# A change to a kernel

A Trainium2 kernel in raw Bass. Each change is traced through the code before it is run; then its result is given, and at the end why.

## The inputs

From the reference program:

~~~python
D_MODEL = 2048
BATCH = 1
SEQ = 256
DEPTH = 1
BRANCH_WIDTH = 1024
N_BRANCH = 3
GLA_HEADS = 4
GLA_DK = 128
GLA_DV = 256
GLA_RANK = 16
GLA_TAU = 16.0
GLA_CHUNK = 64
SWA_Q_HEADS = 16
SWA_KV_HEADS = 2
SWA_HEAD_DIM = 64
SWA_WINDOW = 128
MOBA_HEADS = 8
MOBA_HEAD_DIM = 128
MOBA_BLOCK = 256
MOBA_TOPK = 3
MOBA_Q_CHUNK = 16
DEEPNORM_ALPHA = (2 * DEPTH) ** 0.25
DEEPNORM_BETA = (8 * DEPTH) ** -0.25
LN_EPS = 1e-5
RMS_EPS = 1e-6
IN_SPLITS = (
    GLA_HEADS * GLA_DK, GLA_HEADS * GLA_DK, GLA_HEADS * GLA_DV, GLA_RANK, BRANCH_WIDTH,
    SWA_Q_HEADS * SWA_HEAD_DIM, SWA_KV_HEADS * SWA_HEAD_DIM, SWA_KV_HEADS * SWA_HEAD_DIM, BRANCH_WIDTH,
    MOBA_HEADS * MOBA_HEAD_DIM, MOBA_HEADS * MOBA_HEAD_DIM, MOBA_HEADS * MOBA_HEAD_DIM, BRANCH_WIDTH,
    N_BRANCH * D_MODEL,
)
VALUE_SEGMENTS = (2, 7, 11)
D_IN = sum(IN_SPLITS)
_first_inputs = first_inputs
_narrow_inputs = first_inputs
MIX_WIDTH = D_MODEL
CONV_CH = MIX_WIDTH // 2
CONV_GROUPS = 8
CHUNK = 64
def setup_inputs(seed=0):
    out = dict(first_inputs(seed))
    for name, value in second_inputs(seed + 1).items():
        if name != "x":
            out[name + "_2"] = value
    for name, value in third_inputs(seed + 2).items():
        if name != "x":
            out[name + "_3"] = value
    return out
def setup_inputs(seed=0):
    import zlib
    import numpy as np
    out = dict(_drawn_inputs(seed))
    spreads = {}
    factors = {'swa_sinks': 3.647, 'b_i_3': 6.288}
    for name, (base, spread) in spreads.items():
        noise = np.random.default_rng([zlib.crc32(name.encode()), seed]).standard_normal(out[name].shape)
        drawn = base * np.exp(spread * noise) if base else spread * noise
        out[name] = __import__('jax').numpy.asarray(drawn.astype(out[name].dtype))
    for name, factor in factors.items():
        out[name] = (out[name] * factor).astype(out[name].dtype)
    return out
~~~

## The kernel

This version passes the check below. Parts that the changes do not touch are left out, as marked.

~~~python
import math
from contextlib import ExitStack, contextmanager
import concourse.bass as bass
from concourse import mybir
import numpy as np
F32 = mybir.dt.float32
F32R = mybir.dt.float32r
I32 = mybir.dt.int32
ALU = mybir.AluOpType
ACT = mybir.ActivationFunctionType
AX = mybir.AxisListType.X
ds = bass.ds
P = 128
S = 256
D = 2048
KT = D // P
CH = 2
TW = 512
RING = 4
# ... lines 20 to 25 left out
BW = 1024
# ... lines 27 to 33 left out
C_CG = C_CV + 1024
C_MG = C_CG + BW
CONV_W, SHORT_W, GD_H = 31, 4, 8
# ... lines 37 to 48 left out
C_VC = C_QC + 1024
TOPK = 64
D_FF3 = 8192
SHRINK = 2.0 ** -40
LARGE = 1.0e20
# ... lines 54 to 61 stand in the diff
R_ALL = 64
MERGE = KT // CH + BW // P // CH
WIDTHS = {"bkv": 2 * P, "ba": 16, "va": 384, "vm": 384, "om": 384}
W_KIF = 64 + 8 + 12
MIXED = (0, 1, 2, 6, 7, 3, 4, 5)
class Count:
    def __init__(self):
        self.n, self.i, self.per = {}, None, {}
    def now(self, sem, k=0):
        v = self.n.get(sem, 0)
        self.n[sem] = v + k
        return v if self.i is None else v + self.i * self.per[sem]
    def next(self, sem, k=1):
        self.now(sem, k)
        return self.now(sem)
    @contextmanager
    def loop(self, eng, times, per):
        start = {s: self.n.get(s, 0) for s in per}
        with eng.Fori(0, times) as i:
            self.i, self.per = i, per
            yield i
        self.i, self.per = None, {}
        for s, k in per.items():
            assert self.n.get(s, 0) == start[s] + k, (s, self.n.get(s, 0) - start[s], k)
            self.n[s] = start[s] + times * k
class Section:
    def __init__(self, n, chunks, first, tiles, u0):
        self.n, self.chunks, self.first, self.tiles, self.u0 = n, chunks, first, tuple(tiles), u0
    def more(self, it):
# ... lines 91 to 96 left out
def plan_weights():
# ... lines 98 to 104 left out
    tiles, plan, widths, landed, u0 = [0, 0], {}, [], [], 0
    for name, n in order:
        chunks = {"down2": D_FF2 // P // CH, "down3": D_FF3 // P // CH}.get(name, KT // CH)
        plan[name] = Section(n, chunks, len(widths), tiles, u0)
        total = n * (chunks + BW // P // CH) if name == "merge" else n * chunks
        for c in range(total):
            widths.append(WIDTHS.get(name, TW))
            before = landed[-RING] if len(landed) >= RING else 0
            landed.append(before + 16)
        if name == "merge":
            tiles = [t + n for t in tiles]
        else:
            tiles[u0] += (n + 1) // 2
            tiles[1 - u0] += n // 2
            u0 = (u0 + n) % 2
    return plan, widths, landed
def tiles_of(eng, sec, unroll=False, opens=False):
    n, a, b = sec.n, sec.u0, 1 - sec.u0
    pairs = n // 2
    alone = pairs if unroll else min(1, pairs) if opens else 0
    if pairs - alone == 1:
        alone = pairs
    for i in range(alone):
        yield 2 * i, a, i
        yield 2 * i + 1, b, i
    if alone < pairs:
        with eng.Fori(alone, pairs) as i:
            yield 2 * i, a, i
            yield 2 * i + 1, b, i
    if n % 2:
        yield n - 1, a, pairs
def build(nc, I, out):
    plan, widths, landed = plan_weights()
    ctx = ExitStack()
    with ctx:
        free = [-(-nc.sbuf_base // 32) * 32]
        def sb(name, shape, dt=F32, at=None):
            if at is None:
                at = free[0]
                free[0] += -(-4 * int(np.prod(shape[1:])) // 32) * 32
            return nc.alloc_sbuf_tensor_at(name, shape, dt, offset=at)
        def sem(name):
            return ctx.enter_context(nc.semaphore(name))
# ... lines 148 to 151 left out
        x_hi = sb("x_hi", [P, KT, S], F32R)
        x_lo = sb("x_lo", [P, KT, S], F32R)
# ... lines 154 to 158 left out
        ln_gb = sb("ln_gb", [P, 2, D])
        ln_r = sb("ln_r", [P, 2 * D], F32R, ln_at)
# ... lines 161 to 166 left out
        y1_hi, y1_lo = rounded("y1_hi", 10240, 24, S), rounded("y1_lo", 0, 24, S)
        m_hi, m_lo = rounded("m_hi", 16384, KT, S), rounded("m_lo", 6144, KT, S)
        y_hi, y_lo = rounded("y_hi", 4096, KT, S), rounded("y_lo", 0, KT, S)
        h_hi, h_lo = rounded("h_hi", 16384, RING, CH, S), rounded("h_lo", 18432, RING, CH, S)
        ident_r = sb("ident_r", [P, P], F32R)
        ident = ident_r[:].bitcast(F32)
        ones = sb("ones", [P, P])
        upper = sb("upper", [P, S])
        causal = sb("causal", [P, 384])
        band = sb("band", [P, 384])
        causalT = sb("causalT", [P, 384])
# ... lines 178 to 184 stand in the diff
        alr_w = arena[:, 4096:4096 + KT * G_RANK].rearrange("p (k c) -> p k c", c=G_RANK)
        alr_hi, alr_lo = rounded("alr_hi", 4352, KT, G_RANK), rounded("alr_lo", 4608, KT, G_RANK)
        ps = ctx.enter_context(nc.psum_tensor("ps", [P, 8, 512], F32))
        def area(at, *shape, of=arena):
            n = int(np.prod(shape))
            assert at + n <= ARENA, (at, shape)
            v = of[:, at:at + n]
            if len(shape) == 2:
                v = v.rearrange("p (a b) -> p a b", b=shape[1])
            elif len(shape) == 3:
                v = v.rearrange("p (a b c) -> p a b c", b=shape[1], c=shape[2])
            return v
# ... lines 197 to 215 left out
        tile_done = [sem(f"tile_done{u}") for u in range(2)]
        tile_free = [sem(f"tile_free{u}") for u in range(2)]
        x_landed = [sem(f"x_landed{c}") for c in range(4)]
        par_landed, ln_landed = sem("par_landed"), sem("ln_landed")
        out_written = sem("out_written")
        iotas, consts, ident_ready = sem("iotas"), sem("consts"), sem("ident_ready")
        dve_order, act_order, pool_order = sem("dve_order"), sem("act_order"), sem("pool_order")
        table_ready, tableT_ready, table_zeroed = sem("table_ready"), sem("tableT_ready"), sem("table_zeroed")
# ... lines 224 to 226 left out
        stage_over = sem("stage_over")
# ... lines 228 to 236 left out
            "pre_ready", "log_ready", "forget_ready", "forget_mm", "bias_mm", "bias_out"))
        conv3_done, silu3_done, idx_mm, idx_used = (sem(k) for k in (
            "conv3_done", "silu3_done", "idx_mm", "idx_used"))
        cut_ready, sq3_ready, sums_ready, std3_ready, scale_ready, spread_ready, spread_used = (sem(k) for k in (
# ... lines 241 to 246 stand in the diff
        sq_ready, ss_ready, root_ready = sem("sq_ready"), sem("ss_ready"), sem("root_ready")
        mm_ready, mm_used, vec_ready, act_ready = sem("mm_ready"), sem("mm_used"), sem("vec_ready"), sem("act_ready")
        fac_ready, fac_used = sem("fac_ready"), sem("fac_used")
        lam_landed, hid_ready = sem("lam_landed"), sem("hid_ready")
        conv_ready, silu_done, wide_order = sem("conv_ready"), sem("silu_done"), sem("wide_order")
# ... lines 252 to 260 stand in the diff
        a_sq, a_rn = area(13312, 8, S), area(15360, 4, S)
        a_at = ln_gb[:, 0, 0:4 * 384].rearrange("p (h n) -> p h n", h=4)
        s_q, s_kd, s_v = area(17408, 8, S), area(19456, 2, S), area(20224, 2, P)
        s_kT, s_vT = area(2560, S), area(2816, S, of=arena_r)
# ... lines 265 to 320 left out
        mcw = small[:, 384:432].rearrange("p (k c) -> p k c", k=SHORT_W)
        nar_ba = area(16624, S)
        table = area(0, 1024)
        row = "(k p) c -> p k c"
        params = [
            (table[R_DWW:R_DWW + CONV_W, :], I["conv_dw_w_2"]),
            (table[R_DWB:R_DWB + 1, :], I["conv_dw_b_2"]),
# ... lines 328 to 334 stand in the diff
            (table[R_GLAG:R_GLAG + 1, 0:256], I["gla_norm_g"]),
            (table[R_GLAG:R_GLAG + 1, T_GDNW * P:(T_GDNW + 1) * P], I["gdn_norm_w_2"]),
            (table[R_CM:R_CM + 8, 0:768], I["conv_m_3"].rearrange("k (a c) -> (k a) c", c=768)),
            (gwu, I["gla_w_up"]),
            (alr_w, I["w_in"][:, C_ALR:C_ALR + G_RANK].rearrange("(k p) c -> p k c", p=P)),
            (sinks, I["swa_sinks"].to_broadcast([P, 16])),
            (gdnA, I["gdn_A_log_2"].to_broadcast([P, 8])),
            (gdndt, I["gdn_dt_bias_2"].to_broadcast([P, 8])),
# ... lines 343 to 370 left out
        def _(sp):
            n = Count()
            def held(v):
                return v if isinstance(v, int) else sp.snap(v)
            def load(g, more, pieces):
                if g >= RING:
                    sp.wait_ge(lo_ready[g % RING], g // RING + more)
# ... lines 378 to 392 left out
            def parameters(c):
                if c == RING:
                    sp.wait_ge(table_zeroed, 1)
                if c < RING:
                    return
                for dst, src in params[5 * (c - RING):5 * (c - RING) + 5]:
                    sp.dma_start(dst, src).then_inc(par_landed, 16)
# ... lines 400 to 403 left out
            w = I["w_in"]
# ... lines 405 to 407 left out
            piece_loads("bkv", w, [(C_BK, 2 * P)])
            tile_loads("cqk", w, C_CQ)
            tile_loads("cv", w, C_CV)
            tile_loads("ag", w, C_AG)
# ... lines 412 to 427 stand in the diff
            tile_loads("cgate", w, 1024)
            tile_loads("qkv", w, C_QKV2)
            tile_loads("z", w, C_Z2)
            piece_loads("ba", w, [(C_BA2, 16)])
            tile_loads("wout2", I["w_out_2"], 0)
            tile_loads("gu", I["w_gate_up_2"], 0, second=D_FF2)
            tile_loads("down2", I["w_down_2"], 0)
            w = I["w_in_3"]
# ... lines 436 to 449 left out
            for c in range(4):
                sp.wait_ge(x_cols, 4 * 4 + c + 1)
                sp.dma_start(out.rearrange("(t p) c -> p t c", p=P)[:, :, c * TW:(c + 1) * TW],
                             xtok[:, :, c * TW:(c + 1) * TW]).then_inc(out_written, 16)
            sp.wait_ge(out_written, 4 * 16)
# ... lines 455 to 459 left out
        def _(pool):
# ... lines 461 to 463 left out
            pool.memset(table[:], 0.0).then_inc(table_zeroed, 1)
# ... lines 465 to 467 left out
        def _(pe):
# ... lines 469 to 473 left out
            def chunk(g, more):
                pe.wait_ge(lo_ready[g % RING], g // RING + 1 + more)
            def tile(kind, u, g, more, chunks, src, width, opens=None, side=None):
                for c in range(chunks):
                    s = (g + c) % RING
                    if opens is not None:
                        normed, base = opens
                        if c in (2, 4):
                            transpose_x(range(c + 2, c + 4), normed)
                        pe.wait_ge(xTp_used, base + c + 1)
                    chunk(g + c, more)
                    x = src(c, s)
                    for k in range(CH):
                        for e in range(width // P if kind == "F" else 2):
                            go, end = c == 0 and k == 0, c == chunks - 1 and k == CH - 1
                            if kind == "F":
                                out, go = ps[:, 2 * u + e // 2, (e % 2) * S:(e % 2) * S + S], go and e % 2 == 0
                                end = end and (e % 2 == 1 or e == width // P - 1)
                                wv = [v[:, s, k, e * P:(e + 1) * P] for v in (w_hi, w_lo)]
                                first, last = products(out, wv, [v[:, k, :] for v in x], go, end)
                            else:
                                out = ps[:, 2 * u + e, 0:width]
                                wv = [v[:, s, k, 0:width] for v in (w_hi, w_lo)]
                                first, last = products(out, [v[:, k, e * P:(e + 1) * P] for v in x], wv, go, end)
                            if k == 0 and e == 0 and g + c > 0:
                                first.then_inc(w_used[(g + c - 1) % RING], 1)
                    if c == chunks - 1:
                        last.then_inc(tile_done[u], 1)
                    if side is not None:
                        next(side)
            def stationary(hi, lo, at=0):
                return lambda c, s: [v[:, at + c * CH:at + (c + 1) * CH, :] for v in (hi, lo)]
            def project(name, kind, src=stationary(x_hi, x_lo), width=TW, side=None):
                sec = plan[name]
                for t, u, it in tiles_of(pe, sec, side is not None):
                    pe.wait_ge(tile_free[u], sec.tiles[u] + it)
                    tile(kind, u, sec.chunk(u, 0), sec.more(it), sec.chunks, src, width, side=side)
            def project_opening(name, normed=True, side=None):
                sec, base = plan[name], n.now(xTp_used)
                transpose_x(range(4), normed)
                for t, u, it in tiles_of(pe, sec, side is not None, opens=True):
                    first = isinstance(t, int) and t == 0
                    pe.wait_ge(tile_free[u], sec.tiles[u] + it)
                    tile("F", u, sec.chunk(u, 0), sec.more(it), sec.chunks, stationary(x_hi, x_lo), TW,
                         (normed, base) if first else None, None if first else side)
            def in_parts(parts):
                n.now(y_part, 5)
                def src(c, s):
# ... lines 522 to 524 left out
            def project_pieces(name, ops, side=None):
# ... lines 526 to 529 left out
                pe.wait_ge(tile_free[u], sec.tiles[u])
                for c in range(sec.chunks):
# ... lines 532 to 549 left out
                    if c == sec.chunks - 1:
                        last.then_inc(tile_done[u], 1)
# ... lines 552 to 559 left out
            def transpose_x(groups, normed):
                for g in groups:
# ... lines 562 to 565 left out
                    pe.wait_ge(xTp_used, max(0, n.now(xTp_used, 1) - 3))
# ... lines 567 to 624 left out
            def inputs_of(A):
                if A.kind == "swa":
                    pe.wait_ge(root_ready, n.next(root_ready, 2))
                    pe.wait_ge(tile_free[plan["bkv"].u0], plan["bkv"].taken(0)[1])
# ... lines 629 to 705 left out
            def spread_scales(k, src, heads, at):
                pe.wait_ge(sq3_ready, k + 1)
                pe.wait_ge(o_used, n.now(o_used))
# ... lines 709 to 799 left out
            hidden = lambda c, s: (h_hi[:, s], h_lo[:, s])
# ... lines 801 to 803 left out
            pe.wait_ge(xTp_used, n.now(xTp_used))
# ... lines 805 to 815 left out
            project("av", "T", side=side)
            project("bq", "F", side=side)
            project_pieces("bkv", [("F", 0, P, 0, 0), ("F", P, P, 0, S)], side)
            project("cqk", "F", side=side)
            project("cv", "T", side=side)
            project("ag", "F", side=side)
# ... lines 822 to 837 stand in the diff
            project_opening("cval")
            project("cgate", "F")
            project("qkv", "F")
            project("z", "F")
            def channel_sums(b, src):
                pe.wait_ge(conv_ready, n.next(conv_ready))
                for t in range(8):
                    last = pe.matmul(ps[:, b, 0:S], ones[:], src[:, t, :], start=(t == 0), stop=(t == 7))
                last.then_inc(mm_ready, 1)
            project_pieces("ba", [("F", 0, 16, 0, 0)])
# ... lines 848 to 928 left out
            def mixed(c, s):
                pe.wait_ge(y_part, n.now(y_part) + (2, 3, 5, 5, 5, 5, 6, 6)[c])
# ... lines 931 to 937 left out
        def _(act):
            n = Count()
            def link(ins):
                ins.then_inc(act_order, 1)
                act.wait_ge(act_order, n.next(act_order))
# ... lines 943 to 945 left out
            def split(g, more=0, rows=None):
                s, width = g % RING, TW
                if isinstance(more, int):
                    g, more = g + more * RING, 0
                    if g >= len(widths):
                        return
                    width = widths[g]
                act.wait_ge(w_landed[s], landed[g] + more * 16)
                if g >= RING:
                    act.wait_ge(w_used[s], g // RING + more)
# ... lines 956 to 959 left out
            def splits(sec, u, it, hidden=False, before=None, side=None, every=1):
                for c in range(AHEAD, AHEAD + sec.chunks):
                    if before is not None:
                        before(c - AHEAD)
                    split(sec.chunk(u, c), sec.more(it), c % sec.chunks * CH if hidden else None)
                    if side is not None and (c - AHEAD) % every == every - 1:
                        next(side)
            def pass_by(*names, hidden=False, unroll=False, side=None, every=1):
                for name in names:
                    for t, u, it in tiles_of(act, plan[name], unroll):
                        splits(plan[name], u, it, hidden, side=side, every=every)
            def root_table():
                act.activation(stat[:, 62:63], one, ACT.Sqrt)
            def opening(t, then=None):
                def before(c):
# ... lines 975 to 988 left out
            def load_ln(g, b):
                act.dma_start(ln_gb[:, 0, :], g.to_broadcast([P, D])).then_inc(ln_landed, 16)
                act.dma_start(ln_gb[:, 1, :], b.to_broadcast([P, D])).then_inc(ln_landed, 16)
# ... lines 992 to 1000 left out
            def exp_steps(seq):
# ... lines 1002 to 1006 left out
                for s in range(4 * len(seq) + (8 if late else 6)):
                    g, u = (s - 2) // 4, (s - 2) % 4
                    if u < 2 and 0 <= g < len(seq):
# ... lines 1010 to 1014 left out
                        for t, (c0, c1) in enumerate(((0, P), (P, 384))):
# ... lines 1016 to 1021 left out
                            last = act.activation(A.p[:, u, c0:c1], A.sm[:, u, c0:c1], ACT.Exp,
                                                  bias=nmax[e][:, k:k + 1], **sums)
# ... lines 1024 to 1033 left out
            def third_mixers():
# ... lines 1035 to 1040 left out
                act.activation(t_ef, t_ef, ACT.Ln, bias=one).then_inc(log_ready, 1)
# ... lines 1042 to 1091 left out
            def hi_part3(ready, a, b):
                if ready is not None:
                    act.wait_ge(y3_ready, ready)
                act.activation(y_hi[:, a:b], y3[:, a:b], ACT.Copy).then_inc(y3_hi, 1)
            def first_mixers():
# ... lines 1097 to 1100 left out
                act.activation(a_e[:, 0], a_e[:, 0], ACT.Ln, bias=one).then_inc(gla_act, 1)
# ... lines 1102 to 1125 left out
            def hi_part(p):
# ... lines 1127 to 1129 left out
                act.activation(y1_hi[:, 4 * p:4 * p + 4, :], y1[:, 4 * p:4 * p + 4, :], ACT.Copy).then_inc(y_hi_ready, 1)
# ... lines 1131 to 1136 left out
            def ln_roots():
                act.wait_ge(var_ready, n.next(var_ready))
                act.activation(stat[:, 28:30], stat[:, 26:28], ACT.Sqrt, bias=eps_ln).then_inc(std_ready, 1)
# ... lines 1140 to 1143 left out
            def at_start(t):
                taken = opening(None)
                def before(c):
                    if t == 0:
                        taken(c)
                    elif c == 6:
                        act.wait_ge(par_landed, 16 * len(params))
                        act.activation(alr_hi[:], alr_w, ACT.Copy).then_inc(alr_hi_ready, 1)
# ... lines 1152 to 1159 left out
            for name in ("ag", "bg", "cg"):
                for t, u, it in tiles_of(act, plan[name], True):
                    splits(plan[name], u, it, side=side)
                    act.wait_ge(tile_done[u], plan[name].taken(t)[1])
                    if q >= 2:
                        act.wait_ge(y_gated, q - 1)
                    act.activation(gated[:, q % 2].rearrange("p a s -> p (a s)"),
                                   ps[:, 2 * u:2 * u + 2, :].rearrange("p a s -> p (a s)"), ACT.Silu).then_inc(tile_free[u], 1)
# ... lines 1168 to 1175 stand in the diff
                        if c + AHEAD == sec.chunks - 1:
                            new = g - AHEAD + sec.chunks
                            act.wait_ge(lo_ready[new % RING], new // RING + more)
                            act.dma_start(ring[:, new % RING],
# ... lines 1180 to 1198 stand in the diff
                for t, u, it in tiles_of(act, sec, opens=True):
                    splits(sec, u, it, before=opening(t, then))
                    if u == 0:
                        act.wait_ge(tile_done[0], sec.tiles[0] + it + 1)
                        act.wait_ge(tile_free[1], sec.tiles[1] + it)
                        act.activation(f_sg[:, 0].rearrange("p a s -> p (a s)"),
                                       ps[:, 0:2, :].rearrange("p a s -> p (a s)"), ACT.Silu).then_inc(tile_free[0], 1)
            for t, u, it in tiles_of(act, plan["cval"], True):
# ... lines 1207 to 1209 left out
            before = n.next(vec_ready, 2)
            for t, u, it in tiles_of(act, sec):
                splits(sec, u, it)
                act.wait_ge(tile_done[u], sec.tiles[u] + it + 1)
                act.wait_ge(vec_ready, before - 1 + t)
                act.activation(c_raw[:, u, :, RP:RP + S], ps[:, 2 * u:2 * u + 2, :].rearrange("p a (c s) -> p (a c) s", c=2),
                               ACT.Copy).then_inc(tile_free[u], 1)
            sec = plan["z"]
            for t, u, it in tiles_of(act, sec):
# ... lines 1219 to 1222 left out
                act.wait_ge(tile_done[u], sec.tiles[u] + 1)
                act.activation(c_z[:, 4 * t:4 * t + 4, :].rearrange("p a s -> p (a s)"),
                               ps[:, 2 * u:2 * u + 2, :].rearrange("p a s -> p (a s)"), ACT.Silu).then_inc(tile_free[u], 1)
# ... lines 1226 to 1232 left out
            act.activation(t_e, t_e, ACT.Ln, bias=one).then_inc(act_ready, 1)
            act.wait_ge(mm_ready, n.next(mm_ready, 2))
            act.activation(c_rs, ps[:, 5, 0:S], ACT.Sqrt, bias=eps_ln, scale=1.0 / 1024).then_inc(act_ready, 1)
# ... lines 1236 to 1246 left out
            with n.loop(act, 7, {xp_ready: 4}):
                for g in range(4):
                    act.wait_ge(xp_ready, n.next(xp_ready))
                    act.activation(d_xs[:, 4 * g:4 * g + 4].rearrange("p a b -> p (a b)"), ps[:, g, :],
                                   ACT.Copy).then_inc(xs_ready, 1)
# ... lines 1252 to 1259 left out
            act.wait_ge(tile_free[1], plan["gu"].tiles[1] + plan["gu"].n // 2)
# ... lines 1261 to 1264 left out
            def third_rows():
                for r, name in enumerate(("lam_q1_3", "lam_k1_3", "lam_q2_3", "lam_k2_3")):
                    act.dma_start(lam_rows[:, r], I[name].to_broadcast([P, 64])).then_inc(lam_landed, 16)
                act.wait_ge(kif_landed, 32)
                act.activation(kif_hi[:], kif_w, ACT.Copy).then_inc(kif_hi_ready, 1)
# ... lines 1270 to 1274 left out
            for t, u, it in tiles_of(act, sec, True):
                splits(sec, u, it, side=side)
                act.wait_ge(tile_done[u], sec.taken(t)[1])
                act.activation(e_gate[:, 3 * t:3 * t + 3, :].rearrange("p a s -> p (a s)"),
                               ps[:, 2 * u:2 * u + 2, :].rearrange("p a s -> p (a s)")[:, 0:3 * S],
                               ACT.Sigmoid).then_inc(tile_free[u], 1)
# ... lines 1281 to 1286 left out
            for t, u, it in tiles_of(act, sec, opens=True):
                splits(sec, u, it, before=opening(t, lambda: load_ln(I["ln2_g_3"], I["ln2_b_3"])))
                act.wait_ge(tile_done[u], sec.tiles[u] + it + 1)
                v = f_sg[:, u].rearrange("p a s -> p (a s)")
                act.activation(v, ps[:, 2 * u:2 * u + 2, :].rearrange("p a s -> p (a s)"), ACT.Relu)\
                   .then_inc(tile_free[u], 1)
                act.wait_ge(tile_free[u], sec.tiles[u] + it + 1)
# ... lines 1294 to 1301 left out
        def _(dve):
            n = Count()
            def link(ins):
                ins.then_inc(dve_order, 1)
                dve.wait_ge(dve_order, n.next(dve_order))
            def tt(o, a, b, op):
                return dve.tensor_tensor(o, a, b, op)
# ... lines 1309 to 1314 left out
            tt(ident_r[:], pi, pj, ALU.is_equal).then_inc(ident_ready, 1)
            def constants():
# ... lines 1317 to 1341 left out
                link(tt(ndist[:, P:S], pi, pj, ALU.subtract))
                link(tsc(ndist[:, P:S], ndist[:, P:S], -float(P), ALU.add))
                link(tt(px, pi, pj, ALU.bitwise_xor))
                for lv in range(7):
                    yield
                    link(tsc(py, px, lv, ALU.logical_shift_right))
                    link(tsc(levels[:, lv], py, 1, ALU.is_equal))
                    link(tt(levels[:, lv], levels[:, lv], upper[:, 0:P], ALU.mult))
# ... lines 1350 to 1360 stand in the diff
                    g, more = g + more * RING, 0
                    if g >= len(widths):
                        return
                    width = widths[g]
                dve.wait_ge(hi_ready[s], g // RING + 1 + more)
                last = tt(w_lo[:, s, :, 0:width], ring[:, s, :, 0:width], w_hi[:, s, :, 0:width].bitcast(F32), ALU.subtract)
                if rows is not None:
                    last = tt(h_lo[:, s], hid[:, rows:rows + CH, :], h_hi[:, s].bitcast(F32), ALU.subtract)
                last.then_inc(lo_ready[s], 1)
            def splits(sec, u, it, hidden=False, before=None, side=None, every=1):
                for c in range(AHEAD, AHEAD + sec.chunks):
                    if before is not None:
                        before(c - AHEAD)
                    split(sec.chunk(u, c), sec.more(it), c % sec.chunks * CH if hidden else None)
                    if side is not None and (c - AHEAD) % every == every - 1:
                        next(side)
            def pass_by(*names, side=None, every=1):
                for name in names:
                    for t, u, it in tiles_of(dve, plan[name]):
                        splits(plan[name], u, it, side=side, every=every)
            def opening(t):
                def before(c):
# ... lines 1383 to 1397 left out
            def take_x(groups):
                for g in groups:
                    dve.wait_ge(xh_ready, n.next(xh_ready))
                    lo, hi = (v[:, 2 * g:2 * g + 2, :].rearrange("p a s -> p (a s)") for v in (x_lo, x_hi))
                    tt(lo, ps[:, 4 + g % 4, :], hi.bitcast(F32), ALU.subtract).then_inc(xTp_used, 1)
            def split_y(y, a, b):
                link(dve.tensor_copy(y_hi[:, a:b], y[:, a:b]))
                tt(y_lo[:, a:b], y[:, a:b], y_hi[:, a:b].bitcast(F32), ALU.subtract).then_inc(y_part, 1)
                dve.wait_ge(y_part, n.next(y_part))
            def take(name, dst, kind, width=TW, before=None, side=None):
                sec = plan[name]
                for t, u, it in tiles_of(dve, sec, before is not None or side is not None):
                    splits(sec, u, it, before=before and before(t), side=side)
                    dve.wait_ge(tile_done[u], sec.tiles[u] + it + 1)
                    if kind == "F":
                        per = width // P
                        dve.tensor_copy(dst[:, ds(t * per, per), :].rearrange("p a s -> p (a s)"),
                                        ps[:, 2 * u:2 * u + 2, :].rearrange("p a s -> p (a s)")[:, 0:per * S])\
                           .then_inc(tile_free[u], 1)
                    else:
                        dve.tensor_copy(dst[:, :, ds(t * width, width)], ps[:, 2 * u:2 * u + 2, 0:width])\
                           .then_inc(tile_free[u], 1)
            def take_narrow(name, m, bank, nar, dst):
                u, count = plan[name].taken(0)
                dve.wait_ge(tile_done[u], count)
                dve.tensor_copy(nar[0:m], ps[0:m, 2 * u + bank, 0:S]).then_inc(narrow_ready, 1)
                dve.wait_ge(narrowT_ready, n.next(narrowT_ready))
                dve.tensor_copy(dst, ps[:, 2 * u + bank, S:S + 2 * m]).then_inc(tile_free[u], 1)
                dve.wait_ge(tile_free[u], count)
            def wait_gates(name):
                for t in range(plan[name].n):
                    u, count = plan[name].taken(t)
                    dve.wait_ge(tile_free[u], count)
            def over():
                dve.sem_inc(stage_over, 1)
            def attention_steps(seq, scale, mask, y):
# ... lines 1434 to 1447 left out
                def lowered(g, u):
# ... lines 1449 to 1455 left out
                    else:
# ... lines 1457 to 1468 left out
                        stt(sm, ps[:, 4 + u, 0:384], scale(A), added, ALU.mult, ALU.add).then_inc(logits_used, 1)
# ... lines 1470 to 1479 left out
                def weights(g, u):
# ... lines 1481 to 1483 left out
                    if A.kind == "diff":
# ... lines 1485 to 1490 left out
                        stt(p0[:, P:384], p1[:, P:384], r[:, 3:4], p0[:, P:384], ALU.mult, ALU.add).then_inc(probs_ready, 1)
# ... lines 1492 to 1523 left out
            def centred(c):
                for t in range(2):
                    xv = xtok[:, t, c * TW:(c + 1) * TW]
                    last = stt(xv, xv, stat[:, 2 + 2 * t:3 + 2 * t], ln_gb[:, 0, c * TW:(c + 1) * TW], ALU.subtract, ALU.mult)
                last.then_inc(dve_order, 1)
            def scaled(c):
                dve.wait_ge(dve_order, n.next(dve_order))
                for t in range(2):
                    xv = xtok[:, t, c * TW:(c + 1) * TW]
                    last = stt(xv, xv, stat[:, 28 + t:29 + t], ln_gb[:, 1, c * TW:(c + 1) * TW], ALU.mult, ALU.add)
                last.then_inc(x_cols, 1)
# ... lines 1535 to 1544 stand in the diff
                    dve.wait_ge(tile_free[u], sec.tiles[u] + it + 1)
                    dve.bn_stats(stat[:, 32 + 6 * t:38 + 6 * t], xtok[:, 0, t * TW:(t + 1) * TW])
                    last = dve.bn_stats(tokc[:, 6 * t:6 * t + 6], xtok[:, 1, t * TW:(t + 1) * TW])
                link(last)
                dve.bn_aggr(stat[:, 2:4], stat[:, 32:56])
                link(dve.bn_aggr(stat[:, 4:6], tokc[:, 0:24]))
                dve.tensor_copy(stat[:, 26:28], stat[:, 3:6:2]).then_inc(var_ready, 1)
                dve.wait_ge(ln_landed, n.next(ln_landed, 32))
                centred(0)
                dve.wait_ge(std_ready, n.next(std_ready))
                dve.reciprocal(stat[:, 28:30], stat[:, 28:30]).then_inc(rstd_ready, 1)
                dve.wait_ge(rstd_ready, n.next(rstd_ready))
                scaled(0)
                normed_cols(1)
            def third_mixers():
                dve.wait_ge(kif_hi_ready, 1)
                tt(kif_lo[:], kif_w, kif_hi[:].bitcast(F32), ALU.subtract).then_inc(kif_ready, 1)
# ... lines 1562 to 1588 left out
                dve.tensor_reduce(lam[:, 0:2], lam_prod, AX, ALU.add).then_inc(lam_sum, 1)
# ... lines 1590 to 1701 left out
            def first_mixers():
# ... lines 1703 to 1729 left out
                def level_factors(lv):
                    half = 1 << lv
                    before, after = sides(a_b, lv)
# ... lines 1733 to 1735 left out
                    tt(right, after, mid, ALU.subtract).then_inc(gla_vec, 1)
                def weigh_level(lv):
# ... lines 1738 to 1741 left out
                    dve.sem_inc(gla_fac, 1)
# ... lines 1743 to 1770 left out
                dve.sem_inc(gla_fac, 1)
# ... lines 1772 to 1786 left out
                dve.tensor_copy(s_v[:].rearrange("p a s -> p (a s)"), ps[:, 2 * u, 0:S]).then_inc(tile_free[u], 1)
# ... lines 1788 to 1811 left out
            def lo_part(p):
                dve.wait_ge(y_hi_ready, p + 1)
                v = y1[:, 4 * p:4 * p + 4, :]
                tt(y1_lo[:, 4 * p:4 * p + 4, :], v, y1_hi[:, 4 * p:4 * p + 4, :].bitcast(F32), ALU.subtract).then_inc(y_split, 1)
            made = constants()
            def at_start(t):
                def before(c):
# ... lines 1819 to 1831 left out
            tt(alr_lo[:], alr_w, alr_hi[:].bitcast(F32), ALU.subtract).then_inc(alr_ready, 1)
# ... lines 1833 to 1841 left out
            dve.wait_ge(tile_done[u], count)
# ... lines 1843 to 1850 left out
            for name in ("ag", "bg", "cg"):
                for t, u, it in tiles_of(dve, plan[name], True):
                    splits(plan[name], u, it, side=side)
                    dve.wait_ge(tile_free[u], plan[name].taken(t)[1])
                    if name == "bg" and t == 0:
                        dve.wait_ge(o_used, len(first_pairs))
                    v = y1[:, 4 * q:4 * q + 4, :]
                    tt(v, v, gated[:, q % 2], ALU.mult).then_inc(y_gated, 1)
                    q += 1
# ... lines 1860 to 1885 stand in the diff
                    splits(sec, u, it, before=opening(t))
                    if u == 1:
                        dve.wait_ge(tile_done[1], sec.tiles[1] + it + 1)
                        dve.wait_ge(tile_free[0], sec.tiles[0] + it + 1)
                        tt(hid[:, ds(4 * it, 4), :].rearrange("p a s -> p (a s)"), f_sg[:, 0].rearrange("p a s -> p (a s)"),
                           ps[:, 2:4, :].rearrange("p a s -> p (a s)"), ALU.mult).then_inc(tile_free[1], 1)
            sec = plan["cval"]
            for t, u, it in tiles_of(dve, sec, True):
                splits(sec, u, it, before=opening(t))
                dve.wait_ge(tile_done[u], sec.tiles[u] + it + 1)
                dve.tensor_copy(c_h[:, 4 * t:4 * t + 4, HP:HP + S],
                                ps[:, 2 * u:2 * u + 2, :].rearrange("p a (c s) -> p (a c) s", c=2))\
                   .then_inc(tile_free[u], 1)
# ... lines 1899 to 1907 left out
            def wide_conv(t):
                before = n.now(wide_order, 2 * CONV_W)
                for k in range(CONV_W):
                    for e in range(2):
                        acc = c_acc[:, ds(t + e, 1), :].rearrange("p a s -> p (a s)")
                        win = c_h[:, ds(t + e, 1), k:k + S].rearrange("p a s -> p (a s)")
                        tap, bias = (colp[:, ds(t + e, 1), r:r + 1].rearrange("p a s -> p (a s)")
# ... lines 1915 to 1917 left out
                        else:
                            dve.wait_ge(wide_order, before + 2 * (k - 1) + e + 1)
# ... lines 1920 to 1923 left out
                dve.wait_ge(wide_order, before + 2 * CONV_W)
                yield
            sec = plan["qkv"]
            with n.loop(dve, sec.n // 2, {dve_order: 2 * 3, wide_order: 2 * CONV_W}) as i:
                wide = wide_conv(2 * i)
                for t, u in ((2 * i, sec.u0), (2 * i + 1, 1 - sec.u0)):
# ... lines 1930 to 1934 left out
                    dve.wait_ge(tile_free[u], sec.tiles[u] + i + 1)
# ... lines 1936 to 1952 left out
            dve.sem_inc(conv_ready, 1)
            dve.wait_ge(mm_ready, n.next(mm_ready))
            link(tsc(c_mu, ps[:, 4, 0:S], 1.0 / 1024, ALU.mult))
            tt(c_acc, c_acc, c_mu.unsqueeze(1).to_broadcast([P, 8, S]), ALU.subtract).then_inc(vec_ready, 1)
# ... lines 1957 to 1965 left out
            tt(c_acc, c_acc, c_rs.unsqueeze(1).to_broadcast([P, 8, S]), ALU.mult).then_inc(vec_ready, 1)
# ... lines 1967 to 1973 left out
            dve.sem_inc(fac_ready, 1)
# ... lines 1975 to 1981 left out
            dve.sem_inc(fac_ready, 1)
# ... lines 1983 to 2091 left out
~~~

## The check

Each version is built for the chip and then run in the instruction-level simulator with its race detector on. The run must end, and the outputs must be finite and agree with the reference within bounds. A version can fail by a data race, a semaphore race, a deadlock, NaN or inf, wrong values, a read of memory that it has not written, or a refusal by the build. The simulator fills memory that was never written with NaN and refuses most reads of bytes that still belong to an earlier tile. The race detector takes semaphore waits and drains, with what follows from them, as order. Queue order serves between TensorE's matmuls and transposes, except in the row-tile case below; on another engine it does not order a compute instruction's write after an earlier compute instruction's read, whatever the distance. It also counts as data races, when nothing orders them, two engines on one PSUM bank and 32-partition quadrant, reads included; two matmuls from different row tiles of one tiling mode into one bank and quadrant; and two Pool instructions in which different Q7 cores both read or both write the same 16 partitions, the cores being counted from each operand's start partition. A wait on an engine's compute instruction covers its earlier compute instructions. Most reads of SBUF or PSUM bytes last written under another tensor's name are refused, padding included.

## Change 1, to the kernel above

~~~diff
--- before.py
+++ after.py
@@ -54,8 +54,7 @@
 ROOT_MAX = math.sqrt(2.0 ** 128 / P) * SHRINK
 R_DWW, R_DWB, R_CLG, R_CLB = 0, 31, 32, 33
 R_SCW = 34
-R_BM = R_SCW + SHORT_W * 3
-R_GLAB = R_BM + 6
+R_GLAB = R_SCW + SHORT_W * 3
 R_MNG, R_CNG, R_GLAG = R_GLAB + 1, R_GLAB + 2, R_GLAB + 3
 R_CM = R_GLAG + 1
 T_GDNW = 2
@@ -178,7 +177,6 @@
         ndist = sb("ndist", [P, 384])
         levels = sb("levels", [P, 7, P])
         colp = sb("colp", [P, 8, R_ALL])
-        bmc = sb("bmc", [P, 3, KT])
         small = sb("small", [P, 512])
         alrT = arena[0:G_RANK, 19456:19456 + S]
         gwu = arena[0:G_RANK, 19712:19712 + 512]
@@ -241,6 +239,8 @@
             "cut_ready", "sq3_ready", "sums_ready", "std3_ready", "scale_ready", "spread_ready", "spread_used"))
         lam_sum, lam_exp, y3_ready, y3_hi = sem("lam_sum"), sem("lam_exp"), sem("y3_ready"), sem("y3_hi")
         silu_ready, y_gated, m_split = sem("silu_ready"), sem("y_gated"), sem("m_split")
+        bias_landed, gate_biased, gate_sig, m_ready, m_turned, m_hi_ready = (sem(k) for k in (
+            "bias_landed", "gate_biased", "gate_sig", "m_ready", "m_turned", "m_hi_ready"))
         logits_ready, logits_used = sem("logits_ready"), sem("logits_used")
         max_ready, exp_done, probs_ready = sem("max_ready"), sem("exp_done"), sem("probs_ready")
         probsT_ready, probsT_out, o_ready, o_used = sem("probsT_ready"), sem("probsT_out"), sem("o_ready"), sem("o_used")
@@ -252,9 +252,10 @@
         lm_ready, xp_ready, xs_ready, yp_ready, inv_ready = (sem(k) for k in (
             "lm_ready", "xp_ready", "xs_ready", "yp_ready", "inv_ready"))
         y1 = area(0, 24, S)
-        mergedT = area(6144, KT, S)
-        sig = ln_gb[:, 0, 0:4 * S].rearrange("p (a s) -> p a s", a=4)
-        mtmp = ln_gb[:, 0, 4 * S:8 * S].rearrange("p (a s) -> p a s", a=4)
+        sig = ln_gb[:, 0, 0:2 * TW].rearrange("p (t n) -> p t n", t=2)
+        m_tok = ln_gb[:, 0, 2 * TW:4 * TW].rearrange("p (t n) -> p t n", t=2)
+        m_tok_r = ln_r[:, 2 * TW:4 * TW].rearrange("p (t n) -> p t n", t=2)
+        m_bias = ln_gb[:, 1, 0:3 * TW].rearrange("p (b n) -> p b n", b=3)
         a_qk, a_v = area(6144, 8, S), area(8192, 2, BW)
         a_b, a_e = area(10240, 4, S), area(11264, 2, 4, S)
         a_qe, a_ke = area(13312, 2, 4, S), area(15360, 2, 4, S)
@@ -328,7 +329,6 @@
             (table[R_CLG:R_CLG + 1, :], I["conv_ln_g_2"]),
             (table[R_CLB:R_CLB + 1, :], I["conv_ln_b_2"]),
             (table[R_SCW:R_SCW + 12, :], I["gdn_conv_w_2"].rearrange("k (a c) -> (k a) c", c=1024)),
-            (table[R_BM:R_BM + 6, :], I["b_merge"].rearrange("b (a c) -> (b a) c", c=1024)),
             (table[R_GLAB:R_GLAB + 1, 0:512], I["gla_b"]),
             (table[R_MNG:R_MNG + 1, 0:768], I["m_norm_g_3"]),
             (table[R_CNG:R_CNG + 1, 0:512], I["c_norm_g_3"]),
@@ -412,16 +412,20 @@
             tile_loads("bg", w, C_BG)
             tile_loads("cg", w, C_CG)
             sec = plan["merge"]
-            with sp.Fori(0, 4) as j:
+            for j in range(4):
                 for b in range(3):
-                    gate_at = held(C_MG + b * D + j * TW)
-                    branch_at = held(j * TW)
+                    gate_at, branch_at = C_MG + b * D + j * TW, j * TW
                     for c in range(MERGE):
                         g, more = sec.first + b * MERGE + c, j * (3 * MERGE // RING)
                         if c < sec.chunks:
                             load(g, more, [w[rows(c), ds(gate_at, TW)]])
                         elif c > sec.chunks:
                             load(g, more, [I["w_branch"][rows(b * (BW // P // CH) + c - sec.chunks), ds(branch_at, TW)]])
+                        if b == 0 and c == 2:
+                            sp.wait_ge(tile_free[sec.u0], sec.tiles[sec.u0] + 3 * j)
+                            for k in range(3):
+                                sp.dma_start(m_bias[:, k], I["b_merge"][k:k + 1, ds(branch_at, TW)].to_broadcast([P, TW]))\
+                                  .then_inc(bias_landed, 16)
             tile_loads("wo", I["w_o"], 0)
             w = I["w_in_2"]
             tile_loads("cval", w, 0)
@@ -822,16 +826,27 @@
             project("bg", "F", side=side)
             project("cg", "F", side=side)
             sec = plan["merge"]
-            with pe.Fori(0, 4) as j:
+            def turn_merged(j):
+                pe.wait_ge(m_ready, j + 1)
+                for e in range(4):
+                    for t in range(2):
+                        o = ps[:, 4 + e // 2, (e % 2) * S + t * P:(e % 2) * S + (t + 1) * P]
+                        last = pe.transpose(o.bitcast(F32R), m_tok_r[:, t, e * P:(e + 1) * P], ident_r[:])
+                last.then_inc(m_turned, 1)
+            gate, branch = sec.u0, 1 - sec.u0
+            for j in range(4):
                 for b in range(3):
                     it, g, more = 3 * j + b, sec.first + b * MERGE, j * (3 * MERGE // RING)
-                    gate, branch = sec.u0, 1 - sec.u0
                     pe.wait_ge(tile_free[gate], sec.tiles[gate] + it)
-                    tile("F", gate, g, more, sec.chunks, stationary(x_hi, x_lo), TW)
+                    tile("T", gate, g, more, sec.chunks, stationary(x_hi, x_lo), TW)
+                    if j and b == 0:
+                        turn_merged(j - 1)
                     pe.wait_ge(tile_free[branch], sec.tiles[branch] + it)
                     pe.wait_ge(y_split, 2 * b + 2)
-                    tile("F", branch, g + sec.chunks, more, MERGE - sec.chunks, stationary(y1_hi, y1_lo, 8 * b), TW)
+                    tile("T", branch, g + sec.chunks, more, MERGE - sec.chunks, stationary(y1_hi, y1_lo, 8 * b), TW)
             def merged(c, s):
+                if c == 2 and n.now(m_turned, 1) == 0:
+                    turn_merged(3)
                 pe.wait_ge(m_split, c // 2 + 1)
                 return stationary(m_hi, m_lo)(c, s)
             project("wo", "T", merged)
@@ -1168,8 +1183,12 @@
                     q += 1
             hi_part(5)
             sec = plan["merge"]
-            gate, branch = sec.u0, 1 - sec.u0
-            with act.Fori(0, 4) as j:
+            gate = sec.u0
+            def take_merged(j):
+                act.wait_ge(m_turned, j + 1)
+                act.activation(m_hi[:, 4 * j:4 * j + 4, :].rearrange("p (a b) s -> p a (b s)", a=2), ps[:, 4:6, :], ACT.Copy)\
+                   .then_inc(m_hi_ready, 1)
+            for j in range(4):
                 for b in range(3):
                     g, more = sec.first + b * MERGE + AHEAD, j * (3 * MERGE // RING)
                     for c in range(sec.chunks):
@@ -1180,19 +1199,21 @@
                                           I["w_branch"][b * BW:b * BW + CH * P, ds(j * TW, TW)].rearrange(row, p=P))\
                                .then_inc(w_landed[new % RING], 16)
                         split(g + c, more)
-                    act.wait_ge(tile_done[gate], sec.tiles[gate] + 3 * j + b + 1)
-                    act.wait_ge(tile_free[branch], sec.tiles[branch] + 3 * j + b)
-                    for cb in range(4):
-                        last = act.activation(sig[:, cb], ps[:, 2 * gate + cb // 2, (cb % 2) * S:(cb % 2 + 1) * S], ACT.Sigmoid,
-                                              bias=bmc[:, b, ds(4 * j + cb, 1)])
-                        if cb == 3:
-                            last.then_inc(tile_free[gate], 1)
+                    act.wait_ge(gate_biased, 3 * j + b + 1)
+                    act.activation(sig, sig, ACT.Sigmoid).then_inc(gate_sig, 1)
+                    if j and b == 0:
+                        take_merged(j - 1)
                     for c in range(sec.chunks, MERGE):
                         split(g + c, more)
-            act.wait_ge(stage_over, 1)
-            load_ln(I["ln_g"], I["ln_b"])
-            root_table()
-            pass_by("wo", unroll=True)
+            def before_wo(c):
+                if c == 2:
+                    take_merged(3)
+                if c == 4:
+                    act.wait_ge(stage_over, 1)
+                    load_ln(I["ln_g"], I["ln_b"])
+                    root_table()
+            for t, u, it in tiles_of(act, plan["wo"], True):
+                splits(plan["wo"], u, it, before=before_wo if t == 0 else None)
             ln_roots()
             def hidden_gate(name, then):
                 sec = plan[name]
@@ -1350,11 +1371,8 @@
                 dve.sem_inc(consts, 1)
             def take_table():
                 dve.wait_ge(tableT_ready, 1)
-                link(dve.tensor_copy(colp[:].rearrange("p t r -> p (t r)"), ps[:, 4, :]))
-                for b in range(3):
-                    last = dve.tensor_copy(bmc[:, b, :].rearrange("p (a t) -> p a t", a=2),
-                                           colp[:, :, R_BM + 2 * b:R_BM + 2 * b + 2].rearrange("p t a -> p a t"))
-                last.then_inc(table_ready, 1)
+                dve.tensor_copy(colp[:].rearrange("p t r -> p (t r)"), ps[:, 4, :]).then_inc(table_ready, 1)
+                dve.wait_ge(table_ready, 1)
             def split(g, more=0, rows=None):
                 s, width = g % RING, TW
                 if isinstance(more, int):
@@ -1535,10 +1553,10 @@
             def normed_cols(c):
                 centred(c)
                 scaled(c)
-            def layer_norm(name, hidden=False):
+            def layer_norm(name, hidden=False, before=None):
                 sec = plan[name]
                 for t, u, it in tiles_of(dve, sec, True):
-                    splits(sec, u, it, hidden)
+                    splits(sec, u, it, hidden, before=before if t == 0 else None)
                     dve.wait_ge(tile_done[u], sec.tiles[u] + it + 1)
                     xv = xtok[:, :, t * TW:(t + 1) * TW]
                     stt(xv, xv, ALPHA, ps[:, 2 * u:2 * u + 2, :], ALU.mult, ALU.add).then_inc(tile_free[u], 1)
@@ -1860,26 +1878,43 @@
             lo_part(5)
             sec = plan["merge"]
             gate, branch = sec.u0, 1 - sec.u0
-            with n.loop(dve, 4, {dve_order: 3, m_split: 1}) as j:
+            def take_merged(j):
+                dve.wait_ge(m_hi_ready, j + 1)
+                lo, hi = (v[:, 4 * j:4 * j + 4, :].rearrange("p (a b) s -> p a (b s)", a=2) for v in (m_lo, m_hi))
+                tt(lo, ps[:, 4:6, :], hi.bitcast(F32), ALU.subtract).then_inc(m_split, 1)
+            for j in range(4):
                 for b in range(3):
+                    it = 3 * j + b
                     for c in range(MERGE):
                         split(sec.first + b * MERGE + c + AHEAD, j * (3 * MERGE // RING))
-                    dve.wait_ge(tile_done[branch], sec.tiles[branch] + 3 * j + b + 1)
-                    dve.wait_ge(tile_free[gate], sec.tiles[gate] + 3 * j + b + 1)
-                    up = ps[:, 2 * branch:2 * branch + 2, :].rearrange("p a s -> p (a s)")
-                    sg = sig.rearrange("p a s -> p (a s)")
-                    mt = mtmp.rearrange("p a s -> p (a s)")
-                    md = mergedT[:, ds(4 * j, 4), :].rearrange("p a s -> p (a s)")
-                    tt(md if b == 0 else mt, sg, up, ALU.mult).then_inc(tile_free[branch], 1)
-                    dve.wait_ge(tile_free[branch], sec.tiles[branch] + 3 * j + b + 1)
+                        if c == sec.chunks - 1:
+                            dve.wait_ge(bias_landed, 48 * (j + 1))
+                            dve.wait_ge(tile_done[gate], sec.tiles[gate] + it + 1)
+                            tt(sig, ps[:, 2 * gate:2 * gate + 2, :], m_bias[:, b:b + 1].to_broadcast([P, 2, TW]), ALU.add)\
+                                .then_inc(gate_biased, 1)
+                            dve.wait_ge(gate_biased, it + 1)
+                            dve.sem_inc(tile_free[gate], 1)
+                            if j and b == 0:
+                                take_merged(j - 1)
+                    dve.wait_ge(tile_done[branch], sec.tiles[branch] + it + 1)
+                    dve.wait_ge(gate_sig, it + 1)
+                    if j and b == 0:
+                        dve.wait_ge(m_turned, j)
+                    up = ps[:, 2 * branch:2 * branch + 2, :]
+                    tt(m_tok if b == 0 else sig, sig, up, ALU.mult).then_inc(tile_free[branch], 1)
                     if b:
-                        link(tt(md, md, mt, ALU.add))
-                hi, lo = (v[:, ds(4 * j, 4), :].rearrange("p a s -> p (a s)") for v in (m_hi, m_lo))
-                link(dve.tensor_copy(hi, md))
-                tt(lo, md, hi.bitcast(F32), ALU.subtract).then_inc(m_split, 1)
-                n.now(m_split, 1)
-            over()
-            layer_norm("wo")
+                        dve.wait_ge(tile_free[branch], sec.tiles[branch] + it + 1)
+                        last = tt(m_tok, m_tok, sig, ALU.add)
+                        if b == 2:
+                            last.then_inc(m_ready, 1)
+                        else:
+                            link(last)
+            def before_wo(c):
+                if c == 3:
+                    take_merged(3)
+                    dve.wait_ge(m_split, 4)
+                    over()
+            layer_norm("wo", before=before_wo)
             def hidden_up(name):
                 sec = plan[name]
                 for t, u, it in tiles_of(dve, sec, opens=True):
~~~

### Trace

1. The hunks, in order.
- Row constants: `R_BM` goes, `R_GLAB` becomes 46.
- `bmc` goes.
- Six semaphores are added: `bias_landed`, `gate_biased`, `gate_sig`, `m_ready`, `m_turned`, `m_hi_ready`.
- Views: `mergedT` and `mtmp` go. `sig` is row 0 columns 0:1024 of `ln_gb`, `m_tok` is 1024:2048, `m_bias` is row 1 0:1536. `m_tok_r` is `ln_r[:, 1024:2048]`.
- `params` loses the `b_merge` entry.
- SP: the merge loop is unrolled and three bias DMAs run per j.
- PE: merge tiles become kind "T". `turn_merged` transposes into banks 4 and 5. `merged` calls it for j = 3.
- ACT: sigmoid runs in place on `sig`, `take_merged` writes `m_hi`, and `before_wo` is added.
- DVE: `take_table` loses a link and the `bmc` copies. `layer_norm` gains `before`.
- DVE merge: bias add, products, token-major sum, `take_merged` writes `m_lo`.

2. Table rows. 34 + 12 = 46 for `R_GLAB`. Then 47, 48, 49 follow, and `R_CM` = 50 ends at 58, inside `R_ALL = 64`. ACT waits `16 * len(params)`, which follows the shorter list. `table_ready` is incremented once, and DVE's own wait on 1 replaces the link. These close.

3. SP bias loads. At b = 0, c = 2 SP waits `tile_free[sec.u0]` at tiles + 3j. For j = 1 that value is 3, and DVE gives it at j = 0, b = 2, after its split at c = 7. Could SP block chunks needed to get there? That split reaches chunk 31 + `AHEAD`, while SP has already issued chunk 38. With `AHEAD` at most 3 there is no cycle (its value is left out). Overwriting `m_bias` is safe because DVE waits `gate_biased` before `dve.sem_inc(tile_free[gate], 1)`. `bias_landed` goes 48, 96, 144, 192, and the next three DMAs start only after the earlier wait is past. No partial count can satisfy it.

4. Tiles in kind "T". `out = ps[:, 2*u+e, 0:512]` is one full bank per 128 tokens. Bias, sigmoid and product all use [P, 2, 512]. Each DVE op has one PSUM input, which is legal. `m_bias[:, b:b+1].to_broadcast([P, 2, TW])` gives each token the same feature bias, which is right.

5. Reuse of `sig` by DVE. At b = 0 `tt(m_tok, sig, up)` reads `sig`, and at b = 1 the bias add writes it. Does anything order the two? After the product DVE issues splits that increment `lo_ready`. PE's gate tile for b = 1 waits on those, then increments `tile_done[gate]`, which DVE awaits before the add. A wait on an engine's compute instruction covers its earlier compute instructions, so this closes. At b = 1 and 2 the wait on `tile_free[branch]` orders the product before `tt(m_tok, m_tok, sig, ALU.add)`. In j = 1, `dve.wait_ge(m_turned, j)` precedes the new write of `m_tok`.

6. Banks 4 and 5. `turn_merged(0)` writes them, ACT reads after `m_turned` 1, and DVE reads after `m_hi_ready` 1. `turn_merged(1)` waits `m_ready` 2, which DVE issues after its `take_merged(0)`. ACT's read is covered through `m_hi_ready`. No collision. The layout agrees: bank 4 + e//2, column (e%2)*256 + t*128 maps to `m_hi` tile 4j + e.

7. Deadlock at j = 1, b = 0. PE runs the gate tile, then waits `m_ready` 1, already due from j = 0, b = 2. DVE issues the bias add before `take_merged(0)`. ACT does the sigmoid, then waits `m_turned` 1. DVE then waits `m_hi_ready` 1. The chain runs forward with no cycle.

8. Who writes the bytes that `turn_merged` reads, and under which name? The writes are `tt(m_tok if b == 0 else sig, sig, up, ALU.mult)` and `tt(m_tok, m_tok, sig, ALU.add)`, and `m_tok` is a view of `ln_gb`. The read is `m_tok_r[:, t, e * P:(e + 1) * P]`, a view of `ln_r`. `ln_r` is a separate allocation, `sb("ln_r", [P, 2 * D], F32R, ln_at)`. The line setting `ln_at` is left out, but its name and the size 2*D point to the bytes of `ln_gb`. If it sat elsewhere, the read would be of bytes that no merge line writes. The hi values are written under the F32R name and read back with a bitcast of that same name, as in `hi.bitcast(F32)` and `y1_hi[...].bitcast(F32)`. Here no write goes through `ln_r`. At the first turn (j = 1, b = 0) every byte read was last written as `ln_gb`, and the check refuses such a read. The schedule does not matter.

9. `turn_merged(3)` in `merged`. `project("wo", "T", merged)` has `side` None, so `tiles_of` gets unroll False. With n = 4, `pairs` = 2 and `alone` = 0, giving `eng.Fori(0, 2)`, whose body is traced once. `n.now(m_turned, 1) == 0` holds at the first traced tile, so the turn lies inside the loop body and executes for i = 0 and again for i = 1. What happens on the second trip? `m_ready` is already 4, so PE reads `m_tok_r` again at wo tile 2, chunk 2.

10. Meanwhile ACT, at c = 4 of wo tile 0, waits `stage_over` and calls `load_ln`, whose DMA writes all of `ln_gb[:, 0, :]`. Only DVE waits on `ln_landed`, after all four wo tiles. Nothing orders that DMA with PE's second read, so this is a data race on SBUF. The second write of banks 4 and 5 is itself covered, since PE waited `m_split` 4 at chunk 6 of tile 0. The repeated values are not consumed.

11. `m_lo` at 6144:10240 and `m_hi` at 16384:20480 avoid `y1_lo` (0:6144) and `y1_hi` (10240:16384), which PE still reads. This closes. DVE's `take_merged(3)` at c = 3 follows ACT's at c = 2. PE turns at chunk 2, before its `m_split` wait on 2, which `take_merged(1)` satisfied earlier. No cycle.

12. Weighing. Two faults remain. The cross-name read of `m_tok` through `ln_r` is met first, at j = 1 of the merge, on every schedule. The repeated turn in the wo loop races with the layer norm load and comes later. Should the aliased read be tolerated, the failure would be that data race. The forecast is a refused read of bytes belonging to another tensor.

Verdict before the run: it reads memory that it has not written, or goes out of bounds (chance of passing: 6 in 100).

### Result

The version failed with a data race.

~~~text
RaceCondition: Single-core race (core 0)
READ(ln_r_58) without proper synchronization with prior op WRITE(ln_gb_57) that updates ln_landed to 16, but this READ only waited on ln_landed >= 0. The prior op is SDMA packets on HWDGE queue of Activation (qActDynamicHW) engines 0,1,2,3,4,5,6,7,8,9,10,11,12,13,14,15 (#16 on engine 0).
Prior Instruction I-18550 : ACT DMACopy wait:S[stage_over]>=1 out=[dt.float32@ln_gb_57_set:[[4096, 128], [1, 2048]]] in=[dt.float32@in_ln_g_set:[[0, 128], [1, 2048]]] queue=qActDynamicHW mode=Copy oob_is_err=True cce_op=AluOpType.bypass single_packet=False ant_dge_precooked=True  update:S[ln_landed]+=16
Current Instruction I-8359 :  PE Matmult wait:S[m_ready]>=4 out=[dt.float32r@ps_set+2048:[[4096, 128], [1, 128]]] in=[dt.float32r@ident_r_69_set:[[128, 128], [1, 128]], dt.float32r@ln_r_58_set+1024:[[4096, 128], [1, 128]]] start_tensor_calc=True stop_tensor_calc=True is_transpose=True tile_size=(128, 128) tile_position=(0, 0) 
~~~

## Trying a fix

Steps 9 and 10 found this. I-8359, waiting `m_ready` >= 4, is the PE transpose of `turn_merged(3)` on the looped `wo` body's second trip. I-18550 is ACT's `load_ln` DMA behind `stage_over`; PE waits `ln_landed` >= 0 only. The turn must execute once, at chunk 2.

~~~diff
--- before.py
+++ after.py
@@ -508,7 +508,7 @@
             def stationary(hi, lo, at=0):
                 return lambda c, s: [v[:, at + c * CH:at + (c + 1) * CH, :] for v in (hi, lo)]
-            def project(name, kind, src=stationary(x_hi, x_lo), width=TW, side=None):
+            def project(name, kind, src=stationary(x_hi, x_lo), width=TW, side=None, unroll=False):
                 sec = plan[name]
-                for t, u, it in tiles_of(pe, sec, side is not None):
+                for t, u, it in tiles_of(pe, sec, unroll or side is not None):
                     pe.wait_ge(tile_free[u], sec.tiles[u] + it)
                     tile(kind, u, sec.chunk(u, 0), sec.more(it), sec.chunks, src, width, side=side)
@@ -850,5 +850,5 @@
                 pe.wait_ge(m_split, c // 2 + 1)
                 return stationary(m_hi, m_lo)(c, s)
-            project("wo", "T", merged)
+            project("wo", "T", merged, unroll=True)
             project_opening("cval")
             project("cgate", "F")
~~~

Unrolled, `n.now(m_turned, 1) == 0` holds only at tile 0, so PE reads `m_tok_r` once. That read precedes `m_turned` 4, `m_hi_ready` 4, `m_split` 4, `stage_over` and then the DMA. Tile order, ring counts and waits stay as in the loop, and ACT and DVE already unroll `wo`. The risk is a fault the race hid, such as a later user of banks 4 and 5 in left-out lines; the closed chain outweighs it. Chance of passing: 86 in 100.

The patched version passed the check.

The pass confirms that one unrolled turn for j = 3 leaves no read beside the load, and that the race hid no other fault that the check sees; the patched version was not run on a chip. It is a cure that adds no wait and gives up only the looped PE code of `wo`. "The turn must execute once, at chunk 2" is too strong: by the printed lines, `turn_merged(3)` called before `project` would serve too. "PE reads `m_tok_r` once" holds for that turn only; `turn_merged(0)` to `turn_merged(2)` read it as well.

## Why change 1 failed

The check orders a compute instruction's read against a DMA write only through waits and drains, with what follows from them. A Python condition inside a `Fori` body is decided while the kernel is built, so what it lets in executes on every trip, whereas the chain from `m_turned` to `stage_over` covers the first trip alone.

Before the change, the printed `merge` and `wo` code gave PE no operand in the bytes of `ln_gb`: `mergedT`, `m_hi` and `m_lo` lay elsewhere. `stage_over` then had, of that code, only ACT's and DVE's uses to cover.

On a chip nothing orders the second read and the load either, but the printed code shows no harm. The second transposes fill banks 4 and 5 after `m_split` reached 4, no printed line uses them or the extra `m_turned`, and `transpose_x` later refills those banks. Not run.

The trace in hindsight. Step 12 ranked wrongly because step 8 held that "the check refuses such a read". That followed the check's stated wording on names. It was carried over to `ln_gb` and `ln_r` and called certain on every schedule. The patched version keeps both the `m_tok` writes and the `m_tok_r` reads and passes, so this pair is not refused. The message also sets `ln_r_58` against `ln_gb_57` as the same memory. No printed line explains why the name rule does not bite here, so step 8 deserved doubt instead of certainty.

Steps 9 and 10 had the real fault. Their facts rest on `tiles_of`, `Count.now` and `before_wo`, all printed, and hold on recount. Step 10 also needed `ln_r` to share the bytes of `ln_gb`; `ln_at` is left out, but the message bears this out. Neither step needed the name rule, and both should have outranked step 8.

To carry over. When a one-time action is guarded by a Python condition in code that may be traced inside a `Fori`, check whether the guard runs per trip or only while building, then look for other writers of what the repeated action reads, other uses of what it writes, and waits on the semaphores it increments.
